# A change to a kernel

A Trainium2 kernel in Tile for eight cores. Each change is traced through the code before it is run; then its result is given, and at the end why.

## The inputs

From the reference program:

~~~python
D_MODEL = 2048
BATCH = 1
SEQ = 256
DEPTH = 1
CTX_LEN = 256
GRID_W = 64
MIX_WIDTH = D_MODEL
HYENA_WIDTH = MIX_WIDTH // 2
HYENA_GROUPS = 8
HYENA_PROJ = 3 * HYENA_WIDTH
FILTER_BANDS = 16
FILTER_EMB = 1 + 2 * FILTER_BANDS
FILTER_HIDDEN = 64
FILTER_TARGET = 1e-2
FILTER_FAST_PCT = 0.3
FILTER_SLOW_PCT = 1.5
GLA_HEADS = 8
GLA_DV = (MIX_WIDTH - HYENA_WIDTH) // GLA_HEADS
GLA_DK = GLA_DV // 2
GLA_QK = GLA_HEADS * GLA_DK
GLA_V = GLA_HEADS * GLA_DV
GLA_RANK = 16
GLA_GATE_TAU = 16.0
GLA_CHUNK = 64
GLA_STATE_COLS = GLA_QK + GLA_V + 2 * GLA_RANK
GLA_PROJ = GLA_STATE_COLS + GLA_QK + GLA_V
IN_WIDTH = HYENA_PROJ + GLA_PROJ
D_FF = 5632
NORM_EPS = 1e-6
kernel_name = 'hybrid_hyena_gla_dit_block'
~~~

## The kernel

This version passes the check below. Parts that the changes do not touch are left out, as marked.

~~~python
import numpy as np
import ml_dtypes
import concourse.bass as bass
from concourse import mybir
from concourse.replica_groups import get_hbm_peer
BF = mybir.dt.bfloat16
F32 = mybir.dt.float32
U8 = mybir.dt.uint8
ACT = mybir.ActivationFunctionType
ALU = mybir.AluOpType
CORES = ("core_a", "core_b", "hbm")
SLICES = ("hbm", "core_a", "core_b")
GROUPS = [list(range(8))]
EPS = 1e-6
SIGMA = [4 * (r % 2) + r // 2 for r in range(8)]
PE_CONV = (2, 4, 5)
def input_shard_spec():
    last = lambda n, ax: (None,) * (n - 1) + (ax,)
    return {
        "x": last(3, "hbm"),
        "ctx": last(3, "hbm"),
        "w_in": (None, "hbm", None),
# ... lines 23 to 34 left out
    }
def _constants():
    bf = ml_dtypes.bfloat16
    n = np.arange(128)
    ident = np.eye(128)
# ... lines 40 to 43 left out
    ang = 2 * np.pi * j * (f + 0.5) / 512
    def tiles(a):
        return a.reshape(2, 128, 256).transpose(1, 0, 2).reshape(128, 512)
    dft = np.concatenate([tiles(np.cos(ang)), tiles(np.sin(ang)), tiles(np.cos(ang).T), tiles(np.sin(ang).T)], axis=1).astype(bf)
    mask = (n[:, None] <= n[None, :]).astype(np.uint8)
    mask = np.concatenate([mask, mask], axis=1)
# ... lines 50 to 69 left out
def kernel(tc, ins, outs):
# ... lines 71 to 75 left out
    c_mask = nc.inline_tensor(mask_np, name="c_mask")
# ... lines 77 to 79 left out
    V, S, G, P, SP = nc.vector, nc.scalar, nc.gpsimd, nc.tensor, nc.sync
    pid_s, pid_g, pid_v, pid_a = SP.partition_id(), G.partition_id(), V.partition_id(), S.partition_id()
    my_v = pid_v % 2
# ... lines 83 to 86 left out
    with tc.sbuf_pool(name="sb", bufs=1) as sb, tc.psum_pool(name="ps", bufs=4) as pp, tc.manual_schedule():
        BUFS = {"s16": 3, "s8": 7, "s4": 6, "t2": 6, "t1": 10, "tu": 6}
        def st(shape, dt=BF, name=None, tag=None):
            if tag is None:
                return sb.tile(shape, dt, name=name)
            return sb.tile(shape, dt, name=name, tag=tag, bufs=BUFS[tag])
        def bank(dt=F32, name="bank"):
            return pp.tile([128, 512 if dt == F32 else 1024], dt, name=name, tag="bank", bufs=4)
        def big(name):
            return pp.tile([128, 2, 512], F32, name=name, tag="big", bufs=2)
        def after(later, first):
            tc.add_manual_dep(later.ins, first.ins.name, mybir.DependencyInfo(mybir.DependencyClass.Sync, mybir.DependencyReason.DATA))
        queue = []
        def load(dst, src, depth=4, gate=None):
            d = SP.dma_start(out=dst, in_=src)
            if gate is not None:
                after(d, gate)
            if len(queue) >= depth:
                after(d, queue[-depth])
            queue.append(d)
            return d
        def flat(ap, p="p a b -> p (a b)"):
            return ap.rearrange(p)
        S.preload_act_table_set("silu_and_others")
        crow = st([32, 128], name="crow")
        S.dma_start(out=crow[0:16, :], in_=ins["c"].rearrange("a (k p) -> (a k) p", p=128))
        S.dma_start(out=crow[16:32, :], in_=ins["c_ctx"].rearrange("(k p) -> k p", p=128))
        csm = st([128, 256], name="csm")
        S.dma_start(out=csm[:], in_=c_small[:, :])
        ident, ones = csm[:, 0:128], csm[:, 128:256]
# ... lines 117 to 120 left out
        for dst, src in ((cin, cr), (xin, xr)):
# ... lines 122 to 124 left out
        wmod = ins["w_mod"].rearrange("a (k p) (s n) -> p (a k) s n", p=128, s=6)
        def load_mod(dst, sec, k0, k1, depth=4, gate=None):
            return load(dst, wmod[:, k0:k1, sec, bass.ds(slice_s, 256)], depth, gate)
        for s in (0, 1):
            load_mod(wm1[:, 0:8, s, :], s, 0, 8)
        cf = st([128, 129], F32, name="cf")
        G.dma_start(out=cf[:], in_=c_f32[:, :])
        identf, epst = cf[:, 0:128], cf[:, 128:129]
        bmod = st([1, 6, 256], name="bmod")
        G.dma_start(out=bmod[:], in_=ins["b_mod"].rearrange("a (s n) -> a s n", s=6)[:, :, bass.ds(slice_g, 256)])
        rowa = st([4, 128], name="rowa")
        G.dma_start(out=rowa[0:2, :], in_=ins["g_attn"].rearrange("a (j p) -> (a j) p", p=128))
        G.dma_start(out=rowa[2:4, :], in_=ins["g_ffn"].rearrange("a (j p) -> (a j) p", p=128))
# ... lines 138 to 141 left out
        wg = st([32, 128], name="wg")
# ... lines 143 to 151 left out
        sqv = st([128, 1024], name="sqv", tag="t2")
        def square(col, src, eng):
            if eng is S:
                return S.activation(sqj[:], src, ACT.Square, accum_out=ssq[:, col:col + 1])
            return V.scalar_tensor_tensor(sqv[:], src, 1.0, src, ALU.mult, ALU.mult, accum_out=ssq[:, col:col + 1])
# ... lines 157 to 169 left out
        with tc.collective(replica_groups=GROUPS, shared_outs=[modall[:], ssall[:]], sems=2) as cc:
# ... lines 171 to 174 left out
            zt = st([33, 256], F32, name="zt", tag="t1")
            G.dma_start(out=zt[:], in_=c_zt[:, :])
            w1b = st([33, 64], name="w1b")
            G.dma_start(out=w1b[:], in_=ins["hy_w1"].rearrange("a k n -> (a k) n"))
            fvec = st([64, 3], name="fvec")
            with nc.allow_non_contiguous_dma("64 element vectors"):
                for i, nm in enumerate(("hy_b1", "hy_freq", "hy_b2")):
                    G.dma_start(out=fvec[:, i:i + 1], in_=ins[nm].rearrange("a n -> n a"))
            w2b = st([64, 64], name="w2b")
            G.dma_start(out=w2b[:], in_=ins["hy_w2"].rearrange("a k n -> (a k) n"))
            w3b = st([64, 2, 128], name="w3b")
            w3r = ins["hy_w3"].rearrange("a k (s n) -> (a k) s n", s=2)
            G.dma_start(out=w3b[:], in_=w3r[:, :, bass.ds(pid_g * 128, 128)])
            prA = bank(BF)
            P.transpose(prA[:, 0:4], rowa[:], ident[0:4, 0:4])
            prm = st([128, 4], F32, name="prm")
            V.tensor_copy(prm[:], prA[:, 0:4])
            pm = bank(name="pm")
            def gemv(k0, k1):
                for k in range(k0, k1):
                    for b in range(4):
                        P.matmul(pm[:, 2 * b:2 * b + 2], lhsT=wm1[:, k, b // 2, (b % 2) * 128:(b % 2 + 1) * 128], rhs=sc[:, k:k + 17:16], start=(k == 0 and b == 0), stop=False, skip_group_check=True)
            gemv(0, 8)
            sst = st([128, 4], F32, name="sst")
            V.tensor_tensor(sst[:], ssall[:, 0, :], ssall[:, 1, :], ALU.add)
            rst = st([128, 4], F32, name="rst")
            S.activation(rst[:], sst[:], ACT.Ln, scale=1.0 / 2048, bias=epst)
            S.activation(rst[:], rst[:], ACT.Exp, scale=-0.5)
            def scale_rows(src, t, col):
                V.tensor_scalar(src[:, t, :], src[:, t, :], rst[:, col:col + 1], None, ALU.mult)
            def normalise(key, src, t, col, eng):
                pb = bank(BF)
                for k in range(8):
                    P.transpose(pb[:, k * 128:(k + 1) * 128], src[:, t, k * 128:(k + 1) * 128], ident)
                dst = xT[key][:, :, t * 128:(t + 1) * 128]
                if eng is S:
                    S.activation(dst, pb[:].rearrange("p (k n) -> p k n", k=8), ACT.Copy)
                else:
                    V.tensor_copy(dst, pb[:].rearrange("p (k n) -> p k n", k=8))
            scale_rows(cin, 0, 0)
            scale_rows(cin, 1, 1)
            gemv(8, 16)
            for b in range(4):
                P.matmul(pm[:, 2 * b:2 * b + 2], lhsT=bmod[:, b // 2, (b % 2) * 128:(b % 2 + 1) * 128], rhs=onesr[:, 0:2], start=False, stop=(b == 3), skip_group_check=True)
            V.tensor_copy(mine[:, :, 2:4], pm[:, 0:4].rearrange("p (j c) -> p j c", j=2))
            for j in range(2):
                last_mine = V.tensor_scalar(mine[:, j, 0:2], pm[:, 4 + 2 * j:6 + 2 * j], 1.0, prm[:, j:j + 1], ALU.add, ALU.mult)
            inc1 = cc.remote_dma_broadcast_einops(modall[:], flat(mine[:]), remote_sem=cc.sems[1], repeat="R p f -> S p R f")
            cc.wait_inc(cc.sems[1], inc1, acquire=[modall[:]])
            scale_rows(xin, 0, 2)
            scale_rows(xin, 1, 3)
            normalise("c", cin, 0, 0, S)
            normalise("c", cin, 1, 1, V)
            normalise("x", xin, 0, 2, S)
            normalise("x", xin, 1, 3, V)
            S.preload_act_table_set("silu_and_others")
        win = ins["w_in"].rearrange("a (k p) n -> p (a k) n", p=128)
        wA = st([128, 8, 416], name="wA", tag="s16")
        wQ = st([128, 8, 384], name="wQ")
        wH = st([128, 3, 8, 256], name="wH", tag="s16")
        def load_in(dst, col, step, width, gate=None, split=1):
            n = 8 // split
            for k in range(0, 8, n):
                src = win[:, k:k + n, bass.ds(q_s * step + col, width)] if step else win[:, k:k + n, col:col + width]
                load(dst[:, k:k + n, :], src, gate=gate)
        load_in(wA[:, :, 0:128], 3072, 128, 128)
        load_in(wA[:, :, 128:384], 3584, 256, 256, gate=last_mine, split=2)
# ... lines 242 to 247 left out
        dftr = c_dft[:, :].rearrange("p (a b c) -> p a b c", a=4, b=2)
        load(dft[:, 0:2], dftr[:, 0:2])
        load(dft[:, 2:4], dftr[:, 2:4])
        xsl = st([128, 2, 256], name="xsl")
        load(xsl[:], xr[:, :, bass.ds(q_s * 256, 256)])
        wO = st([128, 16, 256], name="wO", tag="s8")
        wor = ins["w_out"].rearrange("a (k p) n -> p (a k) n", p=128)
        for k in (8, 12, 0, 4):
            load(wO[:, k:k + 4, :], wor[:, k:k + 4, :])
        wm2 = {}
        for s in (2, 4, 3):
            wm2[s] = st([128, 16, 256], name="wm2_%d" % s, tag="s8")
            for k in range(0, 16, 4):
                load_mod(wm2[s][:, k:k + 4, :], s, k, k + 4)
        pcore = st([128, 768], name="pcore")
        G.dma_start(out=pcore[:], in_=c_pcore[bass.ds(pid_g, 1), :, :].rearrange("a p n -> p (a n)"))
        dec = pcore[:, 0:512].rearrange("p (t n) -> p t n", t=2)
        qsel, ksel = pcore[:, 512:640], pcore[:, 640:768]
        G.dma_start(out=wg[0:16, 0:64], in_=ins["gla_wg_f"].rearrange("a k n -> (a k) n"))
        G.dma_start(out=wg[16:32, 64:128], in_=ins["gla_wg_b"].rearrange("a k n -> (a k) n"))
        rowb = st([12, 128], name="rowb")
        G.dma_start(out=rowb[0:9, :], in_=ins["hy_conv"].rearrange("a k (s n) -> (a k s) n", s=3)[:, bass.ds(pid_g * 128, 128)])
        G.dma_start(out=rowb[9:10, :], in_=ins["hy_out_g"][:, :])
        G.dma_start(out=rowb[10:11, :], in_=ins["gla_out_g"][:, :])
        G.dma_start(out=rowb[11:12, 0:64], in_=ins["gla_bg_f"][:, :])
        G.dma_start(out=rowb[11:12, 64:128], in_=ins["gla_bg_b"][:, :])
        msel = st([128, 4, 8], F32, name="msel")
        V.tensor_copy(msel[:], modall[:].rearrange("p (q e) f -> p q e f", e=2)[:, :, bass.ds(my_v, 1), :].rearrange("p q e f -> p q (e f)"))
        for key, o in (("c", 1), ("x", 0)):
            for k in range(8):
                q, j = k // 2, k % 2
                V.tensor_scalar(xT[key][:, k, :], xT[key][:, k, :], msel[:, q, 4 * j + o:4 * j + o + 1], msel[:, q, 4 * j + 2 + o:4 * j + 3 + o], ALU.mult, ALU.add)
        cx, xx = xT["c"], xT["x"]
        w1f = st([33, 64], F32, name="w1f")
        V.tensor_copy(w1f[:], w1b[:])
        fv = st([64, 3], F32, name="fv")
        V.tensor_copy(fv[:], fvec[:])
        frq = st([64, 1], F32, name="frq")
        V.tensor_scalar(frq[:], fv[:, 1:2], float(1.0 / (2 * np.pi)), None, ALU.mult)
        w2f = st([64, 64], F32, name="w2f")
        V.tensor_copy(w2f[:], w2b[:])
        MAGIC = 12582912.0
        def sine(dst, src, bias):
            u = st([64, 256], F32, name="su", tag="t1")
            r = st([64, 256], F32, name="sr", tag="t1")
            V.tensor_scalar(u[:], src, bias, frq[:], ALU.add, ALU.mult)
            V.tensor_scalar(r[:], u[:], MAGIC, None, ALU.add)
            V.tensor_scalar(r[:], r[:], MAGIC, None, ALU.subtract)
            V.tensor_tensor(u[:], u[:], r[:], ALU.subtract)
            S.activation(dst, u[:], ACT.Sin, scale=6.283185)
        f1 = st([64, 256], F32, name="f1", tag="t1")
        f2 = st([64, 256], F32, name="f2", tag="t1")
        pf1 = bank()
        P.matmul(pf1[0:64, 0:256], lhsT=w1f[:], rhs=zt[:], start=True, stop=True)
        sine(f1[:], pf1[0:64, 0:256], fv[:, 0:1])
        pf2 = bank()
        P.matmul(pf2[0:64, 0:256], lhsT=w2f[:], rhs=f1[:], start=True, stop=True)
        sine(f2[:], pf2[0:64, 0:256], fv[:, 2:3])
        w3f = st([64, 256], F32, name="w3f", tag="t1")
        V.tensor_copy(w3f[:], flat(w3b[:]))
        S.preload_act_table_set("natural_log_exp_and_others")
        payA = st([128, 2, 224], name="payA")
        payB = st([128, 2, 160], name="payB")
        payQ = st([128, 512], name="payQ")
        payG = st([128, 256], name="payG")
        payH = st([128, 3, 256], name="payH")
        recA = st([128, 2, 224], name="recA")
        recB = st([128, 2, 160], name="recB")
        recQ = st([128, 512], name="recQ")
        recG = st([128, 256], name="recG")
        recH = [st([128, 256], name="recH%d" % s) for s in range(3)]
        yall = [st([128, 8, 256], name="yall%d" % i, tag="s4") for i in range(2)]
        ymine = st([128, 2, 256], name="ymine")
        mixer_outs = [recA, recB, recQ, recG] + recH + yall
        with tc.collective(replica_groups=GROUPS, shared_outs=[a[:] for a in mixer_outs], sems=9) as cc:
            def swap(dst, src, sem):
                for arm in tc.SwitchCoreId([mybir.EngineType.Pool]):
                    pr = get_hbm_peer(arm.pa)
                    cc.remote_dma(dst, src, remote_sem=cc.sems[sem], pid=pr.peer_pid, routing_id=pr.peer_routing_id, dma_engine_mask=pr.peer_dma_mask)
                cc.wait_inc(cc.sems[sem], 16, acquire=[dst])
            def gather(dst, src, sem):
                inc = cc.remote_dma_broadcast_einops(dst, src, remote_sem=cc.sems[sem], repeat="R p f -> S p R f")
                cc.wait_inc(cc.sems[sem], inc, acquire=[dst])
            mem = lambda ap, i: ap.rearrange("p t (m n) -> p t m n", m=2)[:, :, bass.ds(i, 1), :].rearrange("p t m n -> p t (m n)")
            pc_ = big("pctx")
            for k in range(8):
# ... lines 334 to 337 left out
            S.activation(payA[:, :, 192:224], pc_[:, :, 384:416], ACT.Copy)
            swap(recA[:], payA[:], 0)
            px_ = big("pxvr")
            for k in range(8):
                for t in range(2):
                    P.matmul(px_[:, t, 0:288], lhsT=xx[:, k, t * 128:(t + 1) * 128], rhs=wA[:, k, 128:416], start=(k == 0), stop=(k == 7))
            S.activation(payB[:, :, 0:128], mem(px_[:, :, 0:256], peer_a), ACT.Copy)
            S.activation(payB[:, :, 128:160], px_[:, :, 256:288], ACT.Copy)
            swap(recB[:], payB[:], 1)
            ckv = st([128, 2, 192], name="ckv")
            xv = st([128, 2, 128], name="xv")
            rs = st([128, 4, 32], name="rs")
            V.tensor_tensor(rs[:, 2:4, :], pc_[:, :, 384:416], recA[:, :, 192:224], ALU.add)
            V.tensor_tensor(ckv[:, :, 0:64], mem(pc_[:, :, 0:128], my_v), recA[:, :, 0:64], ALU.add)
            V.tensor_tensor(ckv[:, :, 64:192], mem(pc_[:, :, 128:384], my_v), recA[:, :, 64:192], ALU.add)
            V.tensor_tensor(rs[:, 0:2, :], px_[:, :, 256:288], recB[:, :, 128:160], ALU.add)
            V.tensor_tensor(xv[:], mem(px_[:, :, 0:256], my_v), recB[:, :, 0:128], ALU.add)
            p_q = bank()
            for i, lo in ((0, 0), (1, None)):
# ... lines 357 to 359 left out
            swap(recQ[:], payQ[:], 2)
            def pair_features(w):
                ph = bank()
                for m in range(2):
                    for k in range(8):
                        P.matmul(ph[:, m * 256:(m + 1) * 256], lhsT=w[:, k, m * 128:(m + 1) * 128], rhs=xx[:, k, :], start=(k == 0), stop=(k == 7))
                return ph
            def part(ph, i):
                return ph[:].rearrange("p (m n) -> p m n", m=2)[:, bass.ds(i, 1), :].rearrange("p m n -> p (m n)")
            p_g = pair_features(wQ[:, :, 128:384])
            S.activation(payG[:], part(p_g, peer_a), ACT.Copy)
# ... lines 371 to 390 left out
            cvs = {}
            def hyena_in(s):
                ph = pair_features(wH[:, s, :, :])
                S.activation(payH[:, s, :], part(ph, peer_a), ACT.Copy)
                swap(recH[s][:], payH[:, s, :], 4 + s)
                return ph
            def hyena_conv(s, ph):
                u = st([128, 256], F32, name="u%d" % s, tag="tu")
                V.tensor_tensor(u[:], part(ph, my_v), recH[s][:], ALU.add)
                t = st([128, 256], F32, name="cv%d" % s, tag="tu")
                S.activation(t[:], u[:], ACT.Copy, scale=tap(s, 1))
                V.scalar_tensor_tensor(t[:, 1:256], u[:, 0:255], tap(s, 0), t[:, 1:256], ALU.mult, ALU.add)
                V.scalar_tensor_tensor(t[:, 0:255], u[:, 1:256], tap(s, 2), t[:, 0:255], ALU.mult, ALU.add)
                cvs[s] = t
# ... lines 405 to 407 left out
            V.tensor_tensor(la[0:64, :], lmn[0:64, :], lab[0:64, :], ALU.subtract)
            V.tensor_tensor(la[64:128, 1:512], lab[64:128, 0:511], lmn[64:128, 0:511], ALU.subtract)
            A = st([128, 512], F32, name="A", tag="t2")
            V.tensor_tensor_scan(A[:], la[:], zer[:], 0.0, ALU.add, ALU.add)
            mp = st([128, 2], F32, name="mp")
            mn = st([128, 2], F32, name="mn")
# ... lines 414 to 419 left out
            V.tensor_scalar(rf[64:128, 1:2], A[64:128, 256:257], 1.0 / 16, None, ALU.mult)
            eq = st([128, 256], F32, name="eq", tag="t1")
            ek = st([128, 256], F32, name="ek", tag="t1")
            wc = st([128, 256], name="wc")
            for c in range(2):
                sl = slice(c * 128, (c + 1) * 128)
                S.activation(ek[:, sl], A[:, sl], ACT.Exp, scale=-1.0 / 16, bias=mp[:, c:c + 1])
                S.activation(eq[:, sl], A[:, sl], ACT.Exp, scale=1.0 / 16, bias=mn[:, c:c + 1])
            S.activation(wc[:], A[:, 256:512], ACT.Exp, scale=-1.0 / 16, bias=rf[:, 0:1])
            ph1 = hyena_in(1)
            pq2 = bank()
            P.matmul(pq2[:, 0:256], lhsT=qsel, rhs=payQ[:, 0:256], start=True, stop=False)
            P.matmul(pq2[:, 0:256], lhsT=qsel, rhs=recQ[:, 0:256], start=False, stop=True)
            P.matmul(pq2[:, 256:512], lhsT=ksel, rhs=payQ[:, 256:512], start=True, stop=False)
            P.matmul(pq2[:, 256:512], lhsT=ksel, rhs=recQ[:, 256:512], start=False, stop=True)
            qe = st([128, 256], name="qe")
            ke = st([128, 256], name="ke")
            V.tensor_tensor(ke[:], pq2[:, 256:512], ek[:], ALU.mult)
            V.tensor_tensor(qe[:], pq2[:, 0:256], eq[:], ALU.mult)
            ec = st([128, 4], F32, name="ec")
            bd = st([128, 3], F32, name="bd")
            V.tensor_scalar(bd[0:64, 0:1], A[0:64, 127:128], 1.0 / 16, None, ALU.mult)
            V.tensor_scalar(bd[64:128, 0:1], A[64:128, 128:129], 1.0 / 16, None, ALU.mult)
            V.tensor_tensor(bd[:, 1:2], bd[:, 0:1], mp[:, 0:1], ALU.subtract)
            V.tensor_tensor(bd[:, 2:3], mp[:, 1:2], bd[:, 0:1], ALU.subtract)
            V.tensor_copy(ec[0:64, 2:4], bd[0:64, 1:3])
            V.tensor_scalar(ec[64:128, 2:3], bd[64:128, 2:3], -1.0, None, ALU.mult)
            V.tensor_scalar(ec[64:128, 3:4], bd[64:128, 1:2], -1.0, None, ALU.mult)
            V.tensor_scalar(ec[:, 0:2], mp[:], rf[:, 1:2], None, ALU.subtract)
            S.activation(ec[:], ec[:], ACT.Exp)
            hyena_conv(2, ph2)
            ph0 = hyena_in(0)
# ... lines 452 to 455 left out
            for t in range(2):
                V.tensor_tensor(kw[:, t, :, :], pw[:, t * 128:(t + 1) * 128].rearrange("p (d c) -> p d c", d=2), ckv[:, t, 0:64].unsqueeze(1).to_broadcast([128, 2, 64]), ALU.mult)
            pke = bank(BF)
            for c in range(2):
                P.transpose(pke[:, c * 128:(c + 1) * 128], ke[:, c * 128:(c + 1) * 128], ident)
            keT = st([128, 2, 64], name="keT")
            for c in range(2):
# ... lines 463 to 467 left out
            for c in range(2):
                lo, hi = slice(c * 128, c * 128 + 64), slice(c * 128 + 64, (c + 1) * 128)
                al = slice(c * 128, (c + 1) * 128)
                F, B = slice(0, 64), slice(64, 128)
                P.matmul(psf[:, 0, hi], lhsT=ke[F, al], rhs=qe[F, hi], start=True, stop=True)
                P.matmul(psf[F, 0, lo], lhsT=ke[F, lo], rhs=qe[F, lo], start=True, stop=True)
                P.matmul(psf[B, 0, lo], lhsT=zb[F, :], rhs=qe[F, lo], start=True, stop=True)
                P.matmul(psf[:, 1, lo], lhsT=ke[B, al], rhs=qe[B, lo], start=True, stop=True)
                P.matmul(psf[B, 1, hi], lhsT=ke[B, hi], rhs=qe[B, hi], start=True, stop=True)
                P.matmul(psf[F, 1, hi], lhsT=zb[B, :], rhs=qe[B, hi], start=True, stop=True)
            mask = st([128, 2, 128], U8, name="mask")
            G.dma_start(out=mask[:], in_=c_mask[:, :].rearrange("p (c n) -> p c n", c=2))
            sco = st([128, 2, 128], name="sco")
            S.activation(sco[:], psf[:, 1, 0:256].rearrange("p (c n) -> p c n", c=2), ACT.Copy)
            V.copy_predicated(sco[:], mask[:], psf[:, 0, 0:256].rearrange("p (c n) -> p c n", c=2))
            pus = big("pstate")
            for t in range(2):
                P.matmul(pus[:, 0, 0:128], lhsT=kw[:, t, :, :].rearrange("p d c -> p (d c)"), rhs=ckv[:, t, 64:192], start=(t == 0), stop=(t == 1))
            for c in range(2):
                P.matmul(pus[c * 64:(c + 1) * 64, 1, 0:128], lhsT=keT[:, c, :], rhs=xv[:, c, :], start=True, stop=True)
            Tt = st([128, 2, 128], name="Tt")
            for c in range(2):
                S.activation(Tt[:, c, :], pus[:, 0, 0:128], ACT.Copy, scale=ec[:, c:c + 1])
            ut2 = st([128, 128], F32, name="ut2", tag="t1")
            V.tensor_scalar(ut2[:], pus[:, 1, 0:128], ec[:, 2:3], ec[:, 3:4], ALU.mult, ALU.mult)
            V.tensor_tensor(Tt[0:64, 1, :], ut2[0:64, :], Tt[0:64, 1, :], ALU.add)
            V.tensor_tensor(Tt[64:128, 0, :], ut2[64:128, :], Tt[64:128, 0, :], ALU.add)
            filt = st([128, 2, 256], F32, name="filt", tag="t2")
            hyb = st([1, 128], name="hyb")
            G.dma_start(out=hyb[:], in_=ins["hy_bias"][:, :])
            crw = st([9, 704], name="crw")
            G.dma_start(out=crw[:], in_=ins["ffn_conv"].rearrange("a h w n -> (a h w) n"))
            pf3 = bank()
            for t in range(2):
                P.matmul(pf3[:, t * 256:(t + 1) * 256], lhsT=f2[:, t * 128:(t + 1) * 128], rhs=w3f[:], start=True, stop=True)
            V.tensor_tensor(flat(filt[:]), pf3[:], flat(dec[:]), ALU.mult)
            V.tensor_tensor(filt[0:1, 0, 0:128], filt[0:1, 0, 0:128], hyb[:], ALU.add)
            hsd = st([128, 2, 2, 128], name="hsd", tag="t1")
            V.tensor_tensor(hsd[:, 0, :, :], filt[:, :, 0:128], filt[:, :, 128:256], ALU.add)
            V.tensor_tensor(hsd[:, 1, :, :], filt[:, :, 128:256], filt[:, :, 0:128], ALU.subtract)
            pk = bank()
            for ri in range(2):
# ... lines 510 to 515 left out
            for i in range(2):
                S.activation(ka[:, :, i, :], pkv[:, 0, :, :], ACT.Copy, scale=1.0 / 256)
                S.activation(kb[:, :, i, :], pkv[:, 1, :, :], ACT.Copy, scale=(1.0 if i == 0 else -1.0) / 256)
            pz = bank(BF)
            for t in range(2):
                P.transpose(pz[:, t * 128:(t + 1) * 128], zc[:, t * 128:(t + 1) * 128], ident)
            zT = st([128, 2, 128], name="zT")
            V.tensor_copy(zT[:], pz[:, 0:256].rearrange("p (t c) -> p t c", t=2))
            po = bank()
            for c in range(2):
                sl = slice(c * 128, (c + 1) * 128)
                P.matmul(po[:, sl], lhsT=xv[:, c, :], rhs=sco[:, c, :], start=True, stop=False)
                P.matmul(po[:, sl], lhsT=Tt[:, c, :], rhs=qe[:, sl], start=False, stop=True)
            gs = st([128, 256], F32, name="gs", tag="t1")
            eg = st([128, 256], F32, name="eg", tag="t1")
            V.tensor_tensor(gs[:], part(p_g, my_v), recG[:], ALU.add)
            S.activation(eg[:], gs[:], ACT.Exp, scale=-1.0)
            V.tensor_scalar(eg[:], eg[:], 1.0, None, ALU.add)
            V.reciprocal(eg[:], eg[:])
            V.tensor_tensor(gs[:], gs[:], eg[:], ALU.mult)
            def group_rstd(src, nm):
                sq = st([128, 256], name="sq" + nm, tag="t1")
                S.activation(sq[:], src, ACT.Square)
                pn = bank()
                P.matmul(pn[:, 0:256], lhsT=ones, rhs=sq[:], start=True, stop=True)
                r = st([128, 256], F32, name="r" + nm, tag="t1")
                S.activation(r[:], pn[:, 0:256], ACT.Ln, bias=epst)
                S.activation(r[:], r[:], ACT.Exp, scale=-0.5)
                return r
            ro = group_rstd(po[:, 0:256], "o")
            V.scalar_tensor_tensor(gs[:], po[:, 0:256], prm2[:, 10:11], gs[:], ALU.mult, ALU.mult)
            V.tensor_tensor(ymine[:, 1, :], gs[:], ro[:], ALU.mult)
            gather(yall[1][:], ymine[:, 1, :], 8)
            pZ = bank()
# ... lines 550 to 558 left out
            for r in range(2):
                V.tensor_tensor(yb[:, :, r, :], pZv[:, :, 1 - r, :], kb[:, :, r, :], ALU.mult)
            yf = st([128, 2, 2, 128], name="yf", tag="t1")
            V.tensor_tensor(yf[:], ya[:], yb[:], ALU.add)
            hyena_conv(0, ph0)
            py = bank()
            for f in range(2):
                for r in range(2):
                    P.matmul(py[:, 0:256], lhsT=yf[:, f, r, :], rhs=dft[:, 2 + r, f, :], start=(f == 0 and r == 0), stop=(f == 1 and r == 1))
            hy = st([128, 256], F32, name="hy", tag="t1")
            V.tensor_tensor(hy[:], py[:, 0:256], cvs[0][:], ALU.mult)
            rh = group_rstd(hy[:], "h")
            V.scalar_tensor_tensor(ymine[:, 0, :], hy[:], prm2[:, 9:10], rh[:], ALU.mult, ALU.mult)
            gather(yall[0][:], ymine[:, 0, :], 7)
            gfin = st([128, 256], name="gfin")
        load(gfin[:], ins["g_final"].rearrange("(a n) -> a n", a=1).to_broadcast([128, 256]))
        wup = ins["ffn_w_up"].rearrange("a (k p) (s n) -> p (a k) s n", p=128, s=2)
        wUA = st([128, 16, 2, 256], name="wUA", tag="s16")
        for s in range(2):
            for k in range(0, 16, 4):
                load(wUA[:, k:k + 4, s, :], wup[:, k:k + 4, s, bass.ds(pid_s * 704, 256)])
        wUB = []
        for h in range(2):
            w = st([128, 8, 2, 448], name="wUB%d" % h, tag="s16")
            for s in range(2):
                for k in range(0, 8, 4):
                    load(w[:, k:k + 4, s, :], wup[:, 8 * h + k:8 * h + k + 4, s, bass.ds(pid_s * 704 + 256, 448)])
            wUB.append(w)
            pm2 = bank(name="pm2")
            first = True
            for i, s in enumerate((2, 4, 3)):
                for k in range(16):
                    for j in range(2):
                        P.matmul(pm2[:, 2 * i + j:2 * i + j + 1], lhsT=wm2[s][:, k, j * 128:(j + 1) * 128], rhs=sc[:, k:k + 1], start=first, stop=False, skip_group_check=True)
                        first = False
            for i, s in enumerate((2, 4, 3)):
                for j in range(2):
                    P.matmul(pm2[:, 2 * i + j:2 * i + j + 1], lhsT=bmod[:, s, j * 128:(j + 1) * 128], rhs=onesr[:, 0:1], start=False, stop=(i == 2 and j == 1), skip_group_check=True)
            mod2 = st([128, 3, 2], F32, name="mod2")
            V.tensor_copy(mod2[:], pm2[:, 0:6].rearrange("p (s j) -> p s j", s=3))
            V.scalar_tensor_tensor(mod2[:, 1, :], mod2[:, 1, :], 1.0, prm[:, 2:4], ALU.add, ALU.mult)
            pxt = bank(BF)
            for j in range(2):
                for t in range(2):
                    P.transpose(pxt[:, j * 256 + t * 128:j * 256 + (t + 1) * 128], xsl[:, t, j * 128:(j + 1) * 128], ident)
            xsT = st([128, 2, 256], name="xsT")
            S.activation(xsT[:], pxt[:, 0:512].rearrange("p (j n) -> p j n", j=2), ACT.Copy)
# ... lines 606 to 623 left out
        with tc.collective(replica_groups=GROUPS, shared_outs=[hall[0][:], hall[1][:], ssa[:]], sems=3) as cc:
            incs = []
            pss = bank()
            for j in range(2):
                V.scalar_tensor_tensor(x1T[:, j, :], pO[j][:, 0:256], mod2[:, 0, j:j + 1], xsT[:, j, :], ALU.mult, ALU.add)
                V.tensor_scalar(hm[:, j, 0:256], x1T[:, j, :], mod2[:, 1, j:j + 1], None, ALU.mult)
                incs.append(cc.remote_dma_broadcast_einops(hall[j][:], hm[:, j, :], remote_sem=cc.sems[j], repeat="R p f -> S p R f"))
                S.activation(sq1[:, j, :], x1T[:, j, :], ACT.Square)
                P.matmul(pss[0:1, 0:256], lhsT=ones[:, 0:1], rhs=sq1[:, j, :], start=(j == 0), stop=(j == 1))
            V.tensor_scalar(ssm[:], pss[0:1, 0:256], 128.0, None, ALU.mult)
            incs.append(cc.remote_dma_broadcast_einops(ssa[:], ssm[:], remote_sem=cc.sems[2], repeat="R p f -> S (R p) f"))
            for i, dst in enumerate((hall[0], hall[1], ssa)):
                cc.wait_inc(cc.sems[i], incs[i], acquire=[dst[:]])
        wdn = ins["ffn_w_down"].rearrange("a r n -> (a r) n")
        wD = [st([128, 2, 2048], name="wD%d" % i, tag="s8") for i in range(3)]
        wGf = st([128, 16, 256], name="wGf", tag="s8")
        for i in range(6):
            m = 128 if i < 5 else 64
            load(wD[i // 2][0:m, i % 2, :], wdn[i * 128:i * 128 + m, :])
        for k in range(0, 16, 8):
            load_mod(wGf[:, k:k + 8, :], 5, k, k + 8)
        dg = st([128, 27, 128], name="dg", tag="s8")
        for n_, i in enumerate(PE_CONV):
            m = 128 if i < 5 else 64
            for t in range(9):
                V.tensor_scalar(dg[0:m, n_ * 9 + t, 0:m], ident[0:m, 0:m], cw[0:m, i, t:t + 1], None, ALU.mult)
        prs = bank()
        P.matmul(prs[:, 0:256], lhsT=onesf[:], rhs=ssa[:], start=True, stop=True)
        r2 = st([128, 256], F32, name="r2")
        S.activation(r2[:], prs[:, 0:256], ACT.Ln, bias=epst)
        S.activation(r2[:], r2[:], ACT.Exp, scale=-0.5)
        x1k = st([128, 2, 256], F32, name="x1k", tag="t2")
        px = bank()
        for t in range(2):
            for j in range(2):
                P.transpose(px[:, t * 256 + j * 128:t * 256 + (j + 1) * 128], x1T[:, j, t * 128:(t + 1) * 128], identf)
        S.activation(x1k[:], px[:].rearrange("p (t n) -> p t n", t=2), ACT.Copy)
        S.preload_act_table_set("silu_and_others")
        hid = []
        def up(i, sec, dst, m):
            n = 0
            for j in range(2):
                for R in range(8):
                    k = 2 * SIGMA[R] + j
                    if i < 2:
                        lhsT = wUA[:, k, sec, i * 128:(i + 1) * 128]
                    else:
                        lhsT = wUB[k // 8][:, k % 8, sec, (i - 2) * 128:(i - 2) * 128 + m]
                    P.matmul(dst, lhsT=lhsT, rhs=hall[j][:, R, 0:257], start=(n == 0), stop=(n == 15))
                    n += 1
        def up_tile(i):
            m = 128 if i < 5 else 64
            pa = bank()
            up(i, 0, pa[0:m, 0:257], m)
            pu = bank()
            up(i, 1, pu[0:m, 0:257], m)
            return pa, pu
        def evacuate(i, pa, pu):
            m = 128 if i < 5 else 64
            ab = sb.tile([128, 2], F32, name="ab", tag="ab", bufs=3)
            S.activation(ab[0:m, 0:1], pa[0:m, 256:257], ACT.Copy)
            S.activation(ab[0:m, 1:2], pu[0:m, 256:257], ACT.Copy)
            at = st([128, 256], F32, name="at", tag="tu")
            an = sb.tile([128, 4, 64], BF, name="an", tag="an", bufs=2)
            V.tensor_tensor(at[0:m, :], pa[0:m, 0:256], r2[0:m, :], ALU.mult)
            S.activation(an[0:m].rearrange("p r c -> p (r c)"), at[0:m, :], ACT.Identity, bias=ab[0:m, 0:1])
            ut = st([128, 256], F32, name="ut", tag="tu")
            V.tensor_tensor(ut[0:m, :], pu[0:m, 0:256], r2[0:m, :], ALU.mult)
            return ab, an, ut
        def conv_gate(i, ab, an, ut):
            m = 128 if i < 5 else 64
            sl_ = st([128, 256], F32, name="sl_", tag="tu")
# ... lines 696 to 787 left out
~~~

## The check

Each version is built for the chip and then run in the instruction-level simulator with its race detector on. The run must end, and the outputs must be finite and agree with the reference within bounds. A version can fail by a data race, a semaphore race, a deadlock, NaN or inf, wrong values, a read of memory that it has not written, or a refusal by the build. The simulator fills memory that was never written with NaN and refuses most reads of bytes that still belong to an earlier tile. Tile gives a tile its slot at its first write; tiles of one tag take their slots in the order in which the code first writes them, while other ready work may be reordered; a deadlock over slots is found when the kernel is built.

## Change 1, to the kernel above

~~~diff
--- before.py
+++ after.py
@@ -194,12 +194,50 @@
                 for k in range(k0, k1):
                     for b in range(4):
                         P.matmul(pm[:, 2 * b:2 * b + 2], lhsT=wm1[:, k, b // 2, (b % 2) * 128:(b % 2 + 1) * 128], rhs=sc[:, k:k + 17:16], start=(k == 0 and b == 0), stop=False, skip_group_check=True)
+            w1f = st([33, 64], F32, name="w1f")
+            G.tensor_copy(w1f[:], w1b[:])
+            fv = st([64, 3], F32, name="fv")
+            G.tensor_copy(fv[:], fvec[:])
+            frq = st([64, 1], F32, name="frq")
+            G.tensor_scalar(frq[:], fv[:, 1:2], float(1.0 / (2 * np.pi)), None, ALU.mult)
+            bfr = st([64, 2], F32, name="bfr")
+            G.tensor_scalar(bfr[:], fv[:, 0:3:2], frq[:], None, ALU.mult)
+            w2f = st([64, 64], F32, name="w2f")
+            G.tensor_copy(w2f[:], w2b[:])
+            w3f = st([64, 256], F32, name="w3f", tag="t1")
+            G.tensor_copy(w3f[:], flat(w3b[:]))
+            MAGIC = 12582912.0
+            def sine(dst, src, bias):
+                u = st([64, 256], F32, name="su", tag="t1")
+                r = st([64, 256], F32, name="sr", tag="t1")
+                S.activation(u[:], src, ACT.Identity, scale=frq[:], bias=bias)
+                G.tensor_scalar(r[:], u[:], MAGIC, None, ALU.add)
+                G.tensor_scalar(r[:], r[:], MAGIC, None, ALU.subtract)
+                G.tensor_tensor(u[:], u[:], r[:], ALU.subtract)
+                S.activation(dst, u[:], ACT.Sin, scale=6.283185)
+            f1 = st([64, 256], F32, name="f1", tag="t1")
+            f2 = st([64, 256], F32, name="f2", tag="t1")
+            pf1 = bank()
+            P.matmul(pf1[0:64, 0:256], lhsT=w1f[:], rhs=zt[:], start=True, stop=True)
             gemv(0, 8)
             sst = st([128, 4], F32, name="sst")
             V.tensor_tensor(sst[:], ssall[:, 0, :], ssall[:, 1, :], ALU.add)
             rst = st([128, 4], F32, name="rst")
             S.activation(rst[:], sst[:], ACT.Ln, scale=1.0 / 2048, bias=epst)
             S.activation(rst[:], rst[:], ACT.Exp, scale=-0.5)
+            rowb = st([12, 128], name="rowb")
+            S.dma_start(out=wg[0:16, 0:64], in_=ins["gla_wg_f"].rearrange("a k n -> (a k) n"))
+            S.dma_start(out=wg[16:32, 64:128], in_=ins["gla_wg_b"].rearrange("a k n -> (a k) n"))
+            S.dma_start(out=rowb[9:10, :], in_=ins["hy_out_g"][:, :])
+            S.dma_start(out=rowb[10:11, :], in_=ins["gla_out_g"][:, :])
+            S.dma_start(out=rowb[11:12, 0:64], in_=ins["gla_bg_f"][:, :])
+            S.dma_start(out=rowb[11:12, 64:128], in_=ins["gla_bg_b"][:, :])
+            hyb = st([1, 128], name="hyb")
+            S.dma_start(out=hyb[:], in_=ins["hy_bias"][:, :])
+            mask = st([128, 2, 128], U8, name="mask")
+            S.dma_start(out=mask[:], in_=c_mask[:, :].rearrange("p (c n) -> p c n", c=2))
+            crw = st([9, 704], name="crw")
+            S.dma_start(out=crw[:], in_=ins["ffn_conv"].rearrange("a h w n -> (a h w) n"))
             def scale_rows(src, t, col):
                 V.tensor_scalar(src[:, t, :], src[:, t, :], rst[:, col:col + 1], None, ALU.mult)
             def normalise(key, src, t, col, eng):
@@ -228,6 +266,7 @@
             normalise("x", xin, 0, 2, S)
             normalise("x", xin, 1, 3, V)
             S.preload_act_table_set("silu_and_others")
+            sine(f1[:], pf1[0:64, 0:256], bfr[:, 0:1])
         win = ins["w_in"].rearrange("a (k p) n -> p (a k) n", p=128)
         wA = st([128, 8, 416], name="wA", tag="s16")
         wQ = st([128, 8, 384], name="wQ")
@@ -263,14 +302,7 @@
         G.dma_start(out=pcore[:], in_=c_pcore[bass.ds(pid_g, 1), :, :].rearrange("a p n -> p (a n)"))
         dec = pcore[:, 0:512].rearrange("p (t n) -> p t n", t=2)
         qsel, ksel = pcore[:, 512:640], pcore[:, 640:768]
-        G.dma_start(out=wg[0:16, 0:64], in_=ins["gla_wg_f"].rearrange("a k n -> (a k) n"))
-        G.dma_start(out=wg[16:32, 64:128], in_=ins["gla_wg_b"].rearrange("a k n -> (a k) n"))
-        rowb = st([12, 128], name="rowb")
         G.dma_start(out=rowb[0:9, :], in_=ins["hy_conv"].rearrange("a k (s n) -> (a k s) n", s=3)[:, bass.ds(pid_g * 128, 128)])
-        G.dma_start(out=rowb[9:10, :], in_=ins["hy_out_g"][:, :])
-        G.dma_start(out=rowb[10:11, :], in_=ins["gla_out_g"][:, :])
-        G.dma_start(out=rowb[11:12, 0:64], in_=ins["gla_bg_f"][:, :])
-        G.dma_start(out=rowb[11:12, 64:128], in_=ins["gla_bg_b"][:, :])
         msel = st([128, 4, 8], F32, name="msel")
         V.tensor_copy(msel[:], modall[:].rearrange("p (q e) f -> p q e f", e=2)[:, :, bass.ds(my_v, 1), :].rearrange("p q e f -> p q (e f)"))
         for key, o in (("c", 1), ("x", 0)):
@@ -278,34 +310,6 @@
                 q, j = k // 2, k % 2
                 V.tensor_scalar(xT[key][:, k, :], xT[key][:, k, :], msel[:, q, 4 * j + o:4 * j + o + 1], msel[:, q, 4 * j + 2 + o:4 * j + 3 + o], ALU.mult, ALU.add)
         cx, xx = xT["c"], xT["x"]
-        w1f = st([33, 64], F32, name="w1f")
-        V.tensor_copy(w1f[:], w1b[:])
-        fv = st([64, 3], F32, name="fv")
-        V.tensor_copy(fv[:], fvec[:])
-        frq = st([64, 1], F32, name="frq")
-        V.tensor_scalar(frq[:], fv[:, 1:2], float(1.0 / (2 * np.pi)), None, ALU.mult)
-        w2f = st([64, 64], F32, name="w2f")
-        V.tensor_copy(w2f[:], w2b[:])
-        MAGIC = 12582912.0
-        def sine(dst, src, bias):
-            u = st([64, 256], F32, name="su", tag="t1")
-            r = st([64, 256], F32, name="sr", tag="t1")
-            V.tensor_scalar(u[:], src, bias, frq[:], ALU.add, ALU.mult)
-            V.tensor_scalar(r[:], u[:], MAGIC, None, ALU.add)
-            V.tensor_scalar(r[:], r[:], MAGIC, None, ALU.subtract)
-            V.tensor_tensor(u[:], u[:], r[:], ALU.subtract)
-            S.activation(dst, u[:], ACT.Sin, scale=6.283185)
-        f1 = st([64, 256], F32, name="f1", tag="t1")
-        f2 = st([64, 256], F32, name="f2", tag="t1")
-        pf1 = bank()
-        P.matmul(pf1[0:64, 0:256], lhsT=w1f[:], rhs=zt[:], start=True, stop=True)
-        sine(f1[:], pf1[0:64, 0:256], fv[:, 0:1])
-        pf2 = bank()
-        P.matmul(pf2[0:64, 0:256], lhsT=w2f[:], rhs=f1[:], start=True, stop=True)
-        sine(f2[:], pf2[0:64, 0:256], fv[:, 2:3])
-        w3f = st([64, 256], F32, name="w3f", tag="t1")
-        V.tensor_copy(w3f[:], flat(w3b[:]))
-        S.preload_act_table_set("natural_log_exp_and_others")
         payA = st([128, 2, 224], name="payA")
         payB = st([128, 2, 160], name="payB")
         payQ = st([128, 512], name="payQ")
@@ -344,6 +348,10 @@
             S.activation(payB[:, :, 0:128], mem(px_[:, :, 0:256], peer_a), ACT.Copy)
             S.activation(payB[:, :, 128:160], px_[:, :, 256:288], ACT.Copy)
             swap(recB[:], payB[:], 1)
+            pf2 = bank()
+            P.matmul(pf2[0:64, 0:256], lhsT=w2f[:], rhs=f1[:], start=True, stop=True)
+            sine(f2[:], pf2[0:64, 0:256], bfr[:, 1:2])
+            S.preload_act_table_set("natural_log_exp_and_others")
             ckv = st([128, 2, 192], name="ckv")
             xv = st([128, 2, 128], name="xv")
             rs = st([128, 4, 32], name="rs")
@@ -427,6 +435,15 @@
                 S.activation(eq[:, sl], A[:, sl], ACT.Exp, scale=1.0 / 16, bias=mn[:, c:c + 1])
             S.activation(wc[:], A[:, 256:512], ACT.Exp, scale=-1.0 / 16, bias=rf[:, 0:1])
             ph1 = hyena_in(1)
+            gs = st([128, 256], F32, name="gs")
+            eg = st([128, 256], F32, name="eg", tag="t1")
+            V.tensor_tensor(gs[:], part(p_g, my_v), recG[:], ALU.add)
+            S.activation(eg[:], gs[:], ACT.Abs)
+            S.activation(eg[:], eg[:], ACT.Exp, scale=-1.0)
+            S.activation(eg[:], eg[:], ACT.Ln, bias=1.0)
+            V.scalar_tensor_tensor(eg[:], gs[:], 0.0, eg[:], ALU.min, ALU.subtract)
+            S.activation(eg[:], eg[:], ACT.Exp)
+            V.tensor_tensor(gs[:], gs[:], eg[:], ALU.mult)
             pq2 = bank()
             P.matmul(pq2[:, 0:256], lhsT=qsel, rhs=payQ[:, 0:256], start=True, stop=False)
             P.matmul(pq2[:, 0:256], lhsT=qsel, rhs=recQ[:, 0:256], start=False, stop=True)
@@ -475,8 +492,6 @@
                 P.matmul(psf[:, 1, lo], lhsT=ke[B, al], rhs=qe[B, lo], start=True, stop=True)
                 P.matmul(psf[B, 1, hi], lhsT=ke[B, hi], rhs=qe[B, hi], start=True, stop=True)
                 P.matmul(psf[F, 1, hi], lhsT=zb[B, :], rhs=qe[B, hi], start=True, stop=True)
-            mask = st([128, 2, 128], U8, name="mask")
-            G.dma_start(out=mask[:], in_=c_mask[:, :].rearrange("p (c n) -> p c n", c=2))
             sco = st([128, 2, 128], name="sco")
             S.activation(sco[:], psf[:, 1, 0:256].rearrange("p (c n) -> p c n", c=2), ACT.Copy)
             V.copy_predicated(sco[:], mask[:], psf[:, 0, 0:256].rearrange("p (c n) -> p c n", c=2))
@@ -493,10 +508,6 @@
             V.tensor_tensor(Tt[0:64, 1, :], ut2[0:64, :], Tt[0:64, 1, :], ALU.add)
             V.tensor_tensor(Tt[64:128, 0, :], ut2[64:128, :], Tt[64:128, 0, :], ALU.add)
             filt = st([128, 2, 256], F32, name="filt", tag="t2")
-            hyb = st([1, 128], name="hyb")
-            G.dma_start(out=hyb[:], in_=ins["hy_bias"][:, :])
-            crw = st([9, 704], name="crw")
-            G.dma_start(out=crw[:], in_=ins["ffn_conv"].rearrange("a h w n -> (a h w) n"))
             pf3 = bank()
             for t in range(2):
                 P.matmul(pf3[:, t * 256:(t + 1) * 256], lhsT=f2[:, t * 128:(t + 1) * 128], rhs=w3f[:], start=True, stop=True)
@@ -526,13 +537,6 @@
                 sl = slice(c * 128, (c + 1) * 128)
                 P.matmul(po[:, sl], lhsT=xv[:, c, :], rhs=sco[:, c, :], start=True, stop=False)
                 P.matmul(po[:, sl], lhsT=Tt[:, c, :], rhs=qe[:, sl], start=False, stop=True)
-            gs = st([128, 256], F32, name="gs", tag="t1")
-            eg = st([128, 256], F32, name="eg", tag="t1")
-            V.tensor_tensor(gs[:], part(p_g, my_v), recG[:], ALU.add)
-            S.activation(eg[:], gs[:], ACT.Exp, scale=-1.0)
-            V.tensor_scalar(eg[:], eg[:], 1.0, None, ALU.add)
-            V.reciprocal(eg[:], eg[:])
-            V.tensor_tensor(gs[:], gs[:], eg[:], ALU.mult)
             def group_rstd(src, nm):
                 sq = st([128, 256], name="sq" + nm, tag="t1")
                 S.activation(sq[:], src, ACT.Square)
@@ -571,19 +575,19 @@
             V.scalar_tensor_tensor(ymine[:, 0, :], hy[:], prm2[:, 9:10], rh[:], ALU.mult, ALU.mult)
             gather(yall[0][:], ymine[:, 0, :], 7)
             gfin = st([128, 256], name="gfin")
-        load(gfin[:], ins["g_final"].rearrange("(a n) -> a n", a=1).to_broadcast([128, 256]))
-        wup = ins["ffn_w_up"].rearrange("a (k p) (s n) -> p (a k) s n", p=128, s=2)
-        wUA = st([128, 16, 2, 256], name="wUA", tag="s16")
-        for s in range(2):
-            for k in range(0, 16, 4):
-                load(wUA[:, k:k + 4, s, :], wup[:, k:k + 4, s, bass.ds(pid_s * 704, 256)])
-        wUB = []
-        for h in range(2):
-            w = st([128, 8, 2, 448], name="wUB%d" % h, tag="s16")
+            load(gfin[:], ins["g_final"].rearrange("(a n) -> a n", a=1).to_broadcast([128, 256]))
+            wup = ins["ffn_w_up"].rearrange("a (k p) (s n) -> p (a k) s n", p=128, s=2)
+            wUA = st([128, 16, 2, 256], name="wUA", tag="s16")
             for s in range(2):
-                for k in range(0, 8, 4):
-                    load(w[:, k:k + 4, s, :], wup[:, 8 * h + k:8 * h + k + 4, s, bass.ds(pid_s * 704 + 256, 448)])
-            wUB.append(w)
+                for k in range(0, 16, 4):
+                    load(wUA[:, k:k + 4, s, :], wup[:, k:k + 4, s, bass.ds(pid_s * 704, 256)])
+            wUB = []
+            for h in range(2):
+                w = st([128, 8, 2, 448], name="wUB%d" % h, tag="s16")
+                for s in range(2):
+                    for k in range(0, 8, 4):
+                        load(w[:, k:k + 4, s, :], wup[:, 8 * h + k:8 * h + k + 4, s, bass.ds(pid_s * 704 + 256, 448)])
+                wUB.append(w)
             pm2 = bank(name="pm2")
             first = True
             for i, s in enumerate((2, 4, 3)):
@@ -646,7 +650,7 @@
         for n_, i in enumerate(PE_CONV):
             m = 128 if i < 5 else 64
             for t in range(9):
-                V.tensor_scalar(dg[0:m, n_ * 9 + t, 0:m], ident[0:m, 0:m], cw[0:m, i, t:t + 1], None, ALU.mult)
+                G.tensor_scalar(dg[0:m, n_ * 9 + t, 0:m], ident[0:m, 0:m], cw[0:m, i, t:t + 1], None, ALU.mult)
         prs = bank()
         P.matmul(prs[:, 0:256], lhsT=onesf[:], rhs=ssa[:], start=True, stop=True)
         r2 = st([128, 256], F32, name="r2")
~~~

### Trace

1. The hunks, in order.
 - Hunk 1: `w1f`, `fv`, `frq`, `w2f`, `w3f` move into the first collective and go from V to G. `bfr` is new. `sine` is rewritten across S and G. `pf1` is taken (tag bank, 4 slots) and its matmul precedes `gemv(0, 8)`. The small loads `wg`, `rowb[9:12]`, `hyb`, `mask`, `crw` move to the S queue.
 - Hunk 2: `sine(f1...)` runs after the normalises.
 - Hunks 3 and 4: the old copies of these lines go.
 - Hunk 5: `pf2`, `sine(f2...)` and the Ln/Exp table preload follow swap 1.
 - Hunk 6: `gs` (now untagged) and `eg` (t1) are computed after `hyena_in(1)`, with a new formula.
 - Hunks 7 to 9: old mask, `hyb`, `crw`, `gs` and `eg` lines go.
 - Hunk 10: the gfin, wUA and wUB loads move inside the mixer collective; `pm2` no longer sits under `for h`.
 - Hunk 11: the `dg` writes go from V to G.

2. Is each new G operand legal? `G.tensor_copy(w1f[:], w1b[:])`, the `fv`, `w2f` and `w3f` copies, and `G.tensor_scalar(bfr[:], fv[:, 0:3:2], frq[:], ...)` use SBUF tiles only. The Trainium skill's GPSIMD page bars only PSUM. In `sine` the PSUM source is read by `S.activation(u[:], src, ACT.Identity, scale=frq[:], bias=bias)`, on ScalarE, and G then sees only `u` and `r`. The scale is [64,1] fp32 and matches the 64 partitions of `pf1[0:64, 0:256]`. Legal.

3. Does the sine keep its value? Before: (src + b) * frq. Now: src * frq + b * frq. `fv[:, 0:3:2]` takes columns 0 and 2, so `bfr[:, 0:1]` is b1 * frq and `bfr[:, 1:2]` is b2 * frq. These go to f1 and f2 respectively. Adding MAGIC, 1.5 * 2^23, and writing fp32 `r` in a separate instruction still rounds to an integer. `u` lands in [-0.5, 0.5], and Sin gets at most about 3.1416. The values agree up to rounding.

4. Can consecutive Pool instructions read stale bytes? The GPSIMD page warns that consecutive Pool instructions do not synchronise its cores when partitions cross. Here `r`, `u`, `frq`, `fv` and `bfr` are read on the partitions they were written on, all starting at 0, and Tile also tracks each read-after-write on these tiles. No stale read follows.

5. Can `pf1` starve the bank slots? Printed first writes run prA, pf1, pm, pb0, pb1, pb2, pb3. With four slots, prA, pf1, pm and pb0 fill them. pb1 needs prA, which `V.tensor_copy(prm[:], prA[:, 0:4])` frees. By then `mine` has read pm, so pb2 can take that slot or pb0's. pb3 follows as S and V copy out. pf1 is held until the first S instruction of `sine(f1...)`, which stands after the S normalises. Those need the other three slots, never pf1's. No cycle.

6. Can PE, G and S circle in the first collective? The pf1 matmul waits for `zt` (a G DMA) and `w1f` (a G copy after a G DMA). Both precede the broadcast on G, and neither waits for PE. gemv then proceeds, `mine` is written, and the broadcast and its wait follow. The G instructions of `sine` come later and depend on S only. S reaches them after its Copy work, which waits on PE transposes placed earlier. Every edge points forward in program order.

7. Tag t1 has 10 slots of 1024 bytes. Printed first-write order is now zt, w3f, su, sr, f1, su, sr, f2, eq, ek, eg. The eleventh needs one old tile free: zt ends at the pf1 matmul, and the sine temporaries end at their Sin. w3f and f2 stay until pf3, as they effectively did before. `gs` has left the tag, so the later span holds one fewer. Left-out lines may hold more t1 tiles, but printed pressure does not rise at eq, ek or afterwards.

8. Who writes the moved loads? `rowb[0:9]` stays on G, while rows 9, 10 and both halves of row 11 are written on S, so all 12 rows remain covered. `wg` is allocated before the hunk, and both blocks are still loaded. Its other elements depend on the left-out lines 143 to 151, which stay in front. `mask`, `hyb` and `crw` are written far before their reads under the same names.

9. May these loads run on the S queue? The DMA page ties casts to GpSimd. `mask` is U8 on both sides. For the bf16 tiles the source dtype is not printed, but `crow` and `xsl` load `ins` values into bf16 through S and SP without a cast, and `fvec` is widened to F32 only after landing in bf16. The printed evidence points to bf16 inputs throughout, so no cast arises; this remains an inference for the small vectors.

10. The activation tables. Sin for f1 follows the silu preload, as Sin did before. Between it and the f2 Sin, printed S work is Copy only. The Ln/Exp preload follows f2 and precedes the decay work. Order is kept.

11. Can `pf2` on PE or G stall swap 1? Both `payB` copies and the swap stand before `pf2`, so the peer's data leaves first. G's three sine instructions come after that swap. If G blocks in its wait, the peer's send still does not depend on f2. No cross-core cycle.

12. The new gate. |g|, exp(-|g|), then Ln with bias 1 gives ln(1 + exp(-|g|)). `scalar_tensor_tensor(eg, gs, 0.0, eg, ALU.min, ALU.subtract)` gives min(g, 0) minus that, which is ln sigmoid(g). Exp gives sigmoid(g), and the product is silu. At g = -20: -20 - ln(1 + 2e-9) gives exp(-20), right. At g = 20: 0 - 0 gives 1, right. The Ln argument stays in (1, 2], so neither NaN nor overflow arises. Abs is filler in every set by the ScalarE page, and bias is allowed as an immediate there.

13. Is `gs` ready and its bank live? `p_g` is written before the left-out lines 371 to 390; its `payG` copy is printed, and the recG swap lies in those lines, ahead of any read in the old text too. V now waits for recG earlier, but the peer sends that before hyena_in(1), so no peer waits on this V instruction. The early read also frees p_g's bank before pq2. `gs` is next read by `V.scalar_tensor_tensor(gs[:], po..., gs[:], ...)`. Its growth is 1024 bytes per partition; the total cannot be formed.

14. The moved loads. s16 has three slots: wA and wH are printed, and wUA, wUB0 and wUB1 follow. SP waits for earlier PE readers of wA and wH, and those readers do not need later SP loads. The load chain through `queue[-depth]` remains backward-looking. Formerly `pm2` through `xsT`, at 12 spaces, ran in each `for h` trip; now `wUB.append(w)` is deeper and they run once in the collective. `first = True` resets once, the first matmul starts the bank, `mod2` is formed once, and nothing accumulates over h, so the values match. Left-out lines 606 to 623 are not judged.

15. `dg` on G: `ident` and `cw` are SBUF with the same partition range 0:m. Three tiles times nine taps write indices 0 to 26. In tag s8 (7 slots), wO, three wm2 and three wD fill it; wGf and dg follow readers already issued on PE. The 64-row case writes only 0:64, as before.

16. Weighing: no printed line gives a fault. The riskiest new access is `pf1` held across the normalises, closed by the three remaining bank slots and the order on S. Residual doubt lies in input dtypes on the S queue, left-out t1 users and 1 KiB of space. The forecast is a pass.

Verdict before the run: it passes the check (chance of passing: 80 in 100).

### Result

The version passed the check.

## Why change 1 passed

A near version was refused by the build:

~~~text
ValueError: I-337 (InstTensorScalarPtr): ins[0], tensor 'bank_197', is in PSUM, which the Pool engine (nc.gpsimd) cannot read or write, and the compiler refuses it. Issue this instruction on nc.vector or nc.scalar, or give it a tensor in SBUF
~~~

From that version to this one:

~~~diff
--- before.py
+++ after.py
@@ -201,4 +201,6 @@
             frq = st([64, 1], F32, name="frq")
             G.tensor_scalar(frq[:], fv[:, 1:2], float(1.0 / (2 * np.pi)), None, ALU.mult)
+            bfr = st([64, 2], F32, name="bfr")
+            G.tensor_scalar(bfr[:], fv[:, 0:3:2], frq[:], None, ALU.mult)
             w2f = st([64, 64], F32, name="w2f")
             G.tensor_copy(w2f[:], w2b[:])
@@ -209,5 +211,5 @@
                 u = st([64, 256], F32, name="su", tag="t1")
                 r = st([64, 256], F32, name="sr", tag="t1")
-                G.tensor_scalar(u[:], src, bias, frq[:], ALU.add, ALU.mult)
+                S.activation(u[:], src, ACT.Identity, scale=frq[:], bias=bias)
                 G.tensor_scalar(r[:], u[:], MAGIC, None, ALU.add)
                 G.tensor_scalar(r[:], r[:], MAGIC, None, ALU.subtract)
@@ -265,5 +267,5 @@
             normalise("x", xin, 1, 3, V)
             S.preload_act_table_set("silu_and_others")
-            sine(f1[:], pf1[0:64, 0:256], fv[:, 0:1])
+            sine(f1[:], pf1[0:64, 0:256], bfr[:, 0:1])
         win = ins["w_in"].rearrange("a (k p) n -> p (a k) n", p=128)
         wA = st([128, 8, 416], name="wA", tag="s16")
@@ -349,5 +351,5 @@
             pf2 = bank()
             P.matmul(pf2[0:64, 0:256], lhsT=w2f[:], rhs=f1[:], start=True, stop=True)
-            sine(f2[:], pf2[0:64, 0:256], fv[:, 2:3])
+            sine(f2[:], pf2[0:64, 0:256], bfr[:, 1:2])
             S.preload_act_table_set("natural_log_exp_and_others")
             ckv = st([128, 2, 192], name="ckv")
~~~

The line that could most easily have broken is the first instruction of `sine`. Its `src` is `pf1[0:64, 0:256]` or `pf2[0:64, 0:256]`, both tiles of `bank()`, so PSUM. The change moves the sine arithmetic from V to G, and G may not touch PSUM. The passing version puts that one instruction on ScalarE, `S.activation(u[:], src, ACT.Identity, scale=frq[:], bias=bias)`, which writes the SBUF tile `u`; the three G instructions after it see only `u` and `r`.

The near version had `G.tensor_scalar(u[:], src, bias, frq[:], ALU.add, ALU.mult)` there. The build refused it: `ins[0]`, tensor `bank_197`, in PSUM, on the Pool engine. The message does not say which call it met; the first, with `pf1`, is likely. The rule stands in the message and in the Trainium skill's PSUM page alike.

ScalarE scales before adding the bias, so (src + b) * frq needs b * frq as its bias. That is what `bfr` supplies: columns 0 and 2 of `fv` times `frq`. In the old kernel the same read stood on `V.tensor_scalar`, and VectorE may read PSUM.

On a chip. No chip run of this version is shown, and a pass in the simulator leaves that open.

The trace in hindsight. Step 2 decided it: PSUM is read by ScalarE and G sees only `u` and `r`. Step 3 closed the bias.

Step 5 says "With four slots, prA, pf1, pm and pb0 fill them", and that the normalises "need the other three slots"; on the printed code that holds. Step 14 reads the indentation rightly: in the old text `pm2` stood at the same 12 spaces as `wUB.append(w)`, in the body of `for h`, so it ran on each trip; the new text puts it outside the loop.

Step 11's "If G blocks in its wait" supposes a case that does not arise: `cc.wait_inc` by default holds no engine. Step 10's "Copy only" is false: the `ACT.Identity` that opens the second `sine` also stands between the two Sins, harmlessly, since the ScalarE page counts identity as filler in every set. Step 7 puts eq before ek, though `ek` is written first, and its "printed pressure does not rise" is false: `eg` now overlaps `ek` and `eq`, which makes five printed t1 tiles live there (with `w3f` and `f2`) where there were four, within the ten slots. Step 9 rested on inferred dtypes; the pass settles that the build took these loads. Steps 7, 13 and 14 left open the t1 users, the space and lines 606 to 623; the pass settles these for the check.

To carry over. When arithmetic moves from VectorE to GpSimd, check whether each operand, especially a helper's `src` argument, is a PSUM tile at every call; if ScalarE takes over that read, check that its scale-then-bias order is matched by a pre-scaled bias.
